# A change to a kernel

A Trainium2 kernel in Tile for eight cores. Each change is traced through the code before it is run; then its result is given, and at the end why.

## The inputs

From the reference program:

~~~python
D_MODEL = 1024
BATCH = 1
SEQ = 1024
DEPTH = 1
GLA_HEADS = 4
GLA_DK = 64
GLA_DV = 128
GLA_GATE_RANK = 16
GLA_GATE_TEMP = 16.0
GLA_CHUNK = 64
SWA_HEADS = 8
SWA_KV_HEADS = 2
SWA_HEAD_DIM = 64
SWA_WINDOW = 128
SWA_BLOCK = 128
PEER_HEADS = 8
PEER_N_KEYS = 128
PEER_N_EXPERTS = PEER_N_KEYS * PEER_N_KEYS
PEER_QUERY_DIM = 256
PEER_TOPK = 16
PEER_TOKEN_BLOCK = 128
RMS_EPS = 1e-6
GLA_QK_WIDTH = GLA_HEADS * GLA_DK
GLA_WIDTH = GLA_HEADS * GLA_DV
SWA_WIDTH = SWA_HEADS * SWA_HEAD_DIM
SWA_KV_WIDTH = SWA_KV_HEADS * SWA_HEAD_DIM
MIX_WIDTH = GLA_WIDTH + SWA_WIDTH
IN_WIDTH = 2 * GLA_QK_WIDTH + GLA_WIDTH + GLA_GATE_RANK + GLA_WIDTH + SWA_WIDTH + 2 * SWA_KV_WIDTH
kernel_name = "hymba_gla_swa_peer_adaln"
_drawn_inputs = setup_float32
def setup_float32(seed: int = 0) -> dict:
    key = jax.random.key(0)
    ks = jax.random.split(key, 24)
    f32 = jnp.float32
    n = lambda k, shape, sc: (jax.random.normal(k, shape, f32) * sc)
    gain = lambda k, shape: 1.0 + 0.02 * jax.random.normal(k, shape, f32)
    half = PEER_QUERY_DIM // 2
    return {
        "x": n(ks[0], (BATCH, SEQ, D_MODEL), 1.0),
        "c": n(ks[1], (BATCH, D_MODEL), 1.0),
        "w_ada": n(ks[2], (DEPTH, D_MODEL, 6 * D_MODEL), 0.5 * D_MODEL ** -0.5),
        "b_ada": n(ks[3], (DEPTH, 6 * D_MODEL), 0.02),
        "norm1_g": gain(ks[4], (DEPTH, D_MODEL)),
        "norm2_g": gain(ks[5], (DEPTH, D_MODEL)),
        "w_in": n(ks[6], (DEPTH, D_MODEL, IN_WIDTH), D_MODEL ** -0.5),
        "w_gla_alpha": n(ks[7], (DEPTH, GLA_GATE_RANK, GLA_QK_WIDTH), GLA_GATE_RANK ** -0.5),
        "b_gla_alpha": n(ks[8], (DEPTH, GLA_QK_WIDTH), 0.1),
        "gla_norm_g": gain(ks[9], (DEPTH, GLA_WIDTH)),
        "swa_sinks": n(ks[10], (DEPTH, SWA_HEADS), 0.5),
        "swa_norm_g": gain(ks[11], (DEPTH, SWA_WIDTH)),
        "w_out": n(ks[12], (DEPTH, MIX_WIDTH, D_MODEL), MIX_WIDTH ** -0.5),
        "w_peer_q": n(ks[13], (DEPTH, D_MODEL, PEER_HEADS * PEER_QUERY_DIM), D_MODEL ** -0.5),
        "peer_keys_1": n(ks[14], (DEPTH, PEER_N_KEYS, half), half ** -0.5),
        "peer_keys_2": n(ks[15], (DEPTH, PEER_N_KEYS, half), half ** -0.5),
        "peer_u": n(ks[16], (DEPTH, PEER_N_EXPERTS, D_MODEL), D_MODEL ** -0.5),
        "peer_v": n(ks[17], (DEPTH, PEER_N_EXPERTS, D_MODEL), 0.2),
        "final_g": gain(ks[18], (D_MODEL,)),
    }
def setup_float32(seed=0):
    import zlib
    import numpy as np
    out = dict(_drawn_inputs(seed))
    spreads = {}
    factors = {'norm1_g': 7.195,
     'norm2_g': 64.0,
     'b_gla_alpha': 8.0,
     'gla_norm_g': 22.964,
     'swa_sinks': 200.0,
     'swa_norm_g': 64.0,
     'final_g': 26.028}
    for name, (base, spread) in spreads.items():
        noise = np.random.default_rng([zlib.crc32(name.encode()), seed]).standard_normal(out[name].shape)
        drawn = base * np.exp(spread * noise) if base else spread * noise
        out[name] = __import__('jax').numpy.asarray(drawn.astype(out[name].dtype))
    for name, factor in factors.items():
        out[name] = (out[name] * factor).astype(out[name].dtype)
    return out
def setup_inputs():
    return {k: jnp.asarray(v).astype(jnp.bfloat16) for k, v in setup_float32(0).items()}
~~~

## The kernel

This version passes the check below. Parts that the changes do not touch are left out, as marked.

~~~python
import numpy as np
import concourse.bass as bass
from concourse import mybir
BF = mybir.dt.bfloat16
F32 = mybir.dt.float32
I32 = mybir.dt.int32
AF = mybir.ActivationFunctionType
OP = mybir.AluOpType
AX = mybir.AxisListType
CORES = ("core_a", "core_b", "hbm")
GROUPS = [list(range(8))]
P = 128
NEG = -3.0e38
def input_shard_spec():
    return {
        "w_ada": (None, None, CORES),
        "b_ada": (None, CORES),
        "peer_u": (None, CORES, None),
        "peer_v": (None, CORES, None),
    }
def _cand_pairs():
    return [(i, j) for i in range(16) for j in range(16) if (i + 1) * (j + 1) <= 16]
def kernel(tc, ins, outs):
    nc = tc.nc
    out = outs[0]
    A = {k: v for k, v in ins.items()}
# ... lines 27 to 40 left out
    NCAND = len(pairs)
# ... lines 42 to 45 left out
    with es:
        const = es.enter_context(tc.sbuf_pool(name="const", bufs=1))
        ps = es.enter_context(tc.psum_pool(name="ps", bufs=1))
        utp = es.enter_context(tc.sbuf_pool(name="utp", bufs=1))
        slots = es.enter_context(tc.sbuf_pool(name="slots", bufs=1, side="right"))
        def mm_tile(name="mm"):
            return ps.tile([P, 512], F32, name=name, tag="mm", bufs=3)
        def tp_tile(name="tp"):
            return ps.tile([P, 1024], BF, name=name, tag="tp", bufs=2)
        def tu_tile(dt=BF, name="tu"):
            return ps.tile([P, 1024 if dt == BF else 512], dt, name=name, tag="tu", bufs=1)
        def acc_tile(name="acc"):
            return ps.tile([P, 512], F32, name=name, tag="acc", bufs=2)
        def xchg(dst, src, repeat=None, rearrange=None):
            with tc.collective(replica_groups=GROUPS, shared_outs=[dst], sems=1) as cc:
                (recv,) = cc.sems
                inc = cc.remote_dma_broadcast_einops(dst, src, remote_sem=recv, repeat=repeat, rearrange=rearrange)
                cc.wait_inc(recv, inc, acquire=[dst])
                return cc.last_trigger
        def after(later, earlier, sync=True):
            tc.add_manual_dep(later.ins, earlier.ins.name, mybir.DependencyInfo(
                mybir.DependencyClass.Sync if sync else mybir.DependencyClass.NoSync, mybir.DependencyReason.DATA))
        nc.scalar.preload_act_table_set("natural_log_exp_and_others")
        pid = nc.sync.partition_id()
        identf = const.tile([P, P], F32, name="identf")
        nc.scalar.dma_start(out=identf[:], in_=ident_tab[:, :])
        identb = const.tile([P, P], BF, name="identb")
        nc.vector.tensor_copy(identb[:], identf[:])
        onesb = const.tile([P, P], BF, name="onesb")
        nc.vector.memset(onesb[:], 1.0)
        eps = const.tile([P, 1], F32, name="eps")
        nc.vector.memset(eps[:], 1e-6)
        cols = const.tile([P, 40], F32, name="cols")
        modc = const.tile([P, 48], F32, name="modc")
        gs1 = const.tile([P, 8], F32, name="gs1")
        gs2 = const.tile([P, 8], F32, name="gs2")
        x1T = const.tile([P, 8, P], F32, name="x1T")
        h2T = const.tile([P, 8, P], BF, name="h2T")
        UT = utp.tile([P, 16, 8, P], BF, name="UT", tag="ut")
        def rs_exp(dst, src, tmp, scale):
            nc.scalar.activation(tmp, src, AF.Ln, bias=eps[:, 0:1], scale=scale)
            nc.scalar.activation(dst, tmp, AF.Exp, scale=-0.5)
        fr = tc.sbuf_pool(name="front", bufs=1)
        front = fr.__enter__()
        crow = front.tile([8, P], BF, name="crow")
        nc.sync.dma_start(out=crow[:, :], in_=A["c"][0].rearrange("(r p) -> r p", p=P))
        wada = slots.tile([P, 8, 768], BF, name="wada", tag="ws")
        wsrc = A["w_ada"][0].rearrange("(k p) n -> p k n", p=P)
        nc.scalar.dma_start(out=wada[:, :, 0:384], in_=wsrc[:, :, 0:384])
        xn = front.tile([P, 2, 1024], BF, name="xn", tag="f4b")
# ... lines 96 to 99 left out
        rows = front.tile([14, P], BF, name="rows")
        rows2 = front.tile([18, P], BF, name="rows2")
        nc.scalar.dma_start(out=rows[0:6, :], in_=A["b_ada"][0].rearrange("(r p) -> r p", p=P))
        nc.scalar.dma_start(out=rows[6:14, :], in_=A["norm1_g"][0].rearrange("(r p) -> r p", p=P))
        for r0, nr, name in ((16, 2, "b_gla_alpha"), (0, 8, "norm2_g"), (8, 4, "gla_norm_g"), (12, 4, "swa_norm_g")):
            nc.gpsimd.dma_start(out=rows2[r0:r0 + nr, :], in_=A[name][0].rearrange("(r p) -> r p", p=P))
        win = slots.tile([P, 8, 2320], BF, name="win", tag="big")
        isrc = A["w_in"][0].rearrange("(k p) n -> p k n", p=P)
        nc.sync.dma_start(out=win[:, :, 256:512], in_=isrc[:, :, 256:512])
        dneg = front.tile([P, 256], F32, name="dneg")
        nc.sync.dma_start(out=dneg[:], in_=swa_tab[bass.ds(pid * 128, 128), :])
        pmask = front.tile([P, 8], F32, name="pmask")
        nc.sync.dma_start(out=pmask[:], in_=pm_tab[bass.ds(pid, 1), :].squeeze(0).partition_broadcast(P))
        walpha = front.tile([16, 256], BF, name="walpha")
        nc.gpsimd.dma_start(out=walpha[:], in_=A["w_gla_alpha"][0])
        causal = front.tile([P, P], F32, name="causal")
        nc.gpsimd.dma_start(out=causal[:], in_=causal_tab[:, :])
        sinkb = front.tile([P, 8], BF, name="sinkb")
        nc.gpsimd.dma_start(out=sinkb[:], in_=A["swa_sinks"][0].partition_broadcast(P))
        bias_s = front.tile([P, 8, 256], F32, name="bias_s")
# ... lines 120 to 123 left out
        sc1 = front.tile([P, 8], F32, name="sc1")
# ... lines 125 to 129 left out
        ck = front.tile([P, 8, 2], BF, name="ck")
# ... lines 131 to 141 left out
        modm = front.tile([P, 6], F32, name="modm")
# ... lines 143 to 145 left out
        modall = front.tile([P, 8, 6], F32, name="modall")
        sent = xchg(modall[:], modm[:], repeat="R p f -> S p R f")
        for a, b in ((512, 1040), (1552, 2320), (0, 256), (1040, 1552)):
            after(nc.sync.dma_start(out=win[:, :, a:b], in_=isrc[:, :, a:b]), sent)
        wout = slots.tile([P, 8, 1024], BF, name="wout", tag="ws")
        after(nc.sync.dma_start(out=wout[:], in_=A["w_out"][0].rearrange("(k p) n -> p k n", p=P)), sent)
        kn = front.tile([P, 2, P], BF, name="kn")
        after(nc.sync.dma_start(out=kn[:, 0, :], in_=A["peer_keys_1"][0]), sent)
        after(nc.sync.dma_start(out=kn[:, 1, :], in_=A["peer_keys_2"][0]), sent)
        keysT = const.tile([P, 2, P], BF, name="keysT")
        usrc = A["peer_u"][0].rearrange("(e p) (k d) -> p e k d", p=P, k=8)
        for e in range(0, 16, 4):
            after(nc.sync.dma_start(out=UT[:, e:e + 4, :, :], in_=usrc[:, e:e + 4, :, :]), sent)
        def turn_u(e):
            ups = tu_tile(name="ups")
            for k in range(8):
                nc.tensor.transpose(ups[:, 128 * k:128 * k + 128], UT[:, e, k, :], identb[:])
            for hh in range(2):
                cp = nc.scalar.copy if hh else nc.vector.tensor_copy
                cp(UT[:, e, 4 * hh:4 * hh + 4, :].rearrange("p k t -> p (k t)"), ups[:, 512 * hh:512 * hh + 512])
        sqj = front.tile([P, 2, 1024], BF, name="sqj", tag="f4a")
        rsx = front.tile([P, 2], F32, name="rsx")
        rsd = front.tile([P, 2], F32, name="rsd")
        dg = front.tile([P, 2, 2, P], BF, name="dg")
# ... lines 170 to 176 left out
        for k2 in range(4):
            xp = mm_tile("xp") if k2 < 3 else acc_tile("xp")
            for k in (2 * k2, 2 * k2 + 1):
                for t in range(2):
                    for hl in range(2):
                        nc.tensor.matmul(xp[:, 256 * (k % 2) + 128 * t:256 * (k % 2) + 128 * t + 128],
                                         xn[:, t, 128 * k:128 * k + 128], dg[:, t, hl, :], start=(hl == 0), stop=(hl == 1))
                xr.append(xp[:, 256 * (k % 2):256 * (k % 2) + 256])
        nc.vector.tensor_copy(modc[:], modall[:].rearrange("p r f -> p (r f)"))
        shift1, scale1, gate1 = modc[:, 0:8], modc[:, 8:16], modc[:, 16:24]
        shift2, scale2, gate2 = modc[:, 24:32], modc[:, 32:40], modc[:, 40:48]
        nc.vector.scalar_tensor_tensor(gs1[:], scale1, 1.0, cols[:, 8:16], OP.add, OP.mult)
        hT = front.tile([P, 8, 2, 256], BF, name="hT")
        hf = front.tile([P, 8, 256], F32, name="hf")
        for k in range(8):
            nc.scalar.activation(hT[:, k, 0, :], xr[k], AF.Identity, bias=shift1[:, k:k + 1], scale=gs1[:, k:k + 1])
            nc.vector.tensor_scalar(hf[:, k, :], xr[k], gs1[:, k:k + 1], shift1[:, k:k + 1], OP.mult, OP.add)
            (nc.gpsimd if k % 2 else nc.vector).tensor_tensor(hT[:, k, 1, :], hf[:, k, :], hT[:, k, 0, :], OP.subtract)
        rps2 = tp_tile("rps2")
        nc.tensor.transpose(rps2[:, 0:18], rows2[:, :], identb[0:18, 0:18])
        nc.vector.tensor_copy(cols[:, 16:34], rps2[:, 0:18])
        nc.vector.scalar_tensor_tensor(gs2[:], scale2, 1.0, cols[:, 16:24], OP.add, OP.mult)
        xT = front.tile([P, 8, P], BF, name="xT")
        xps = tp_tile("xps")
        for k in range(8):
            nc.tensor.transpose(xps[:, 128 * k:128 * k + 128], xn[:, 1, 128 * k:128 * k + 128], identb[:])
        nc.vector.tensor_copy(xT[:].rearrange("p k t -> p (k t)"), xps[:])
        for h in range(8):
            nc.gpsimd.tensor_scalar(bias_s[:, h, :], dneg[:], float(2.0 ** -(h + 1)), None, OP.mult)
        OWN = slice(128, 256)
        def projT(dst, lhs, tok):
            n = 0
            for k in range(8):
                for s in range(2):
                    nc.tensor.matmul(dst, lhs(k), hT[:, k, s, tok], start=(n == 0), stop=(n == 15))
                    n += 1
        def proj(dst, a, b, tok, parts=2):
            n = 0
            for k in range(8):
                for s in range(parts):
                    nc.tensor.matmul(dst, hT[:, k, s, tok], win[:, k, a:b], start=(n == 0), stop=(n == 8 * parts - 1))
                    n += 1
        pK = mm_tile("pK")
        for p in range(2):
            projT(pK[:, 128 * p:128 * p + 128], lambda k, p=p: win[:, k, 256 + 128 * p:384 + 128 * p], OWN)
        pA = mm_tile("pA")
        projT(pA[0:16, 0:128], lambda k: win[:, k, 1024:1040], OWN)
        aT = front.tile([16, P], F32, name="aT")
        nc.vector.tensor_copy(aT[:], pA[0:16, 0:128])
        walf = front.tile([16, 256], F32, name="walf")
        nc.vector.tensor_copy(walf[:], walpha[:])
        pZ = acc_tile("pZ")
        for p in range(2):
            nc.tensor.matmul(pZ[:, 128 * p:128 * p + 128], walf[:, 128 * p:128 * p + 128], aT[:], start=True, stop=True)
        kT = front.tile([P, 2, P], F32, name="kT")
        nc.vector.tensor_copy(kT[:].rearrange("p a b -> p (a b)"), pK[:, 0:256])
        za = front.tile([P, 2, P], F32, name="za")
        zm = front.tile([P, 2, P], F32, name="zm")
# ... lines 235 to 241 left out
        cs = front.tile([P, 2, P], F32, name="cs")
        onesf = front.tile([P, P], F32, name="onesf")
        nc.vector.memset(onesf[:], 1.0)
        for p in range(2):
            nc.vector.tensor_tensor_scan(cs[:, p, :], onesf[:], zm[:, p, :], 0.0, OP.mult, OP.add)
        pV = mm_tile("pV")
        proj(pV[:], 512, 1024, OWN)
        vg = front.tile([P, 512], F32, name="vg")
        nc.scalar.copy(vg[:], pV[:])
        pay = front.tile([P, 260], F32, name="pay")
        nc.vector.tensor_copy(pay[:, 256:258], cs[:, :, 127])
        nc.vector.memset(pay[:, 258:260], 0.0)
        last = front.tile([P, 2], F32, name="last")
        nc.vector.tensor_scalar(last[:], cs[:, :, 127], 1.0 / 16, None, OP.mult)
        kh = front.tile([P, 2, P], F32, name="kh")
# ... lines 257 to 259 left out
        pKh = acc_tile("pKh")
        for p in range(2):
            nc.tensor.transpose(pKh[:, 128 * p:128 * p + 128], kh[:, p, :], identf[:])
        khT = front.tile([P, 256], F32, name="khT")
        nc.vector.tensor_copy(khT[:], pKh[:, 0:256])
        for p in range(2):
            pS = acc_tile("pS")
            nc.tensor.matmul(pS[:, 0:256], khT[:, 128 * p:128 * p + 128], vg[:, 256 * p:256 * p + 256], start=True, stop=True)
            nc.vector.tensor_copy(pay[0:64, 128 * p:128 * p + 128], pS[0:64, 0:128])
            nc.vector.tensor_copy(pay[64:128, 128 * p:128 * p + 128], pS[64:128, 128:256])
        allst = front.tile([P, 8, 260], F32, name="allst")
        xchg(allst[:], pay[:], repeat="R p f -> S p R f")
        qsp = front.tile([P, 8, P], F32, name="qsp")
        nc.gpsimd.memset(qsp[:], 0.0)
        pQ = mm_tile("pQ")
        for j in range(4):
            projT(pQ[:, 128 * j:128 * j + 128],
                  lambda k, j=j: win[:, k, 1552 + 128 * j:1680 + 128 * j], OWN)
        pqv = pQ[:].rearrange("p (j t) -> p j t", t=P)
        qspv = qsp[:].rearrange("p (g j u) t -> p g u j t", g=2, u=2)
        for g in range(2):
            for u in range(2):
                nc.scalar.activation(qspv[64 * g:64 * g + 64, g, u], pqv[64 * u:64 * u + 64, 2 * g:2 * g + 2], AF.Copy, scale=0.125)
        pKs = mm_tile("pKs")
        projT(pKs[:, 0:256], lambda k: win[:, k, 2064:2192], slice(0, 256))
        ksT = front.tile([P, 256], F32, name="ksT")
        nc.vector.tensor_copy(ksT[:], pKs[:, 0:256])
        sink = front.tile([P, 8], F32, name="sink")
        nc.vector.tensor_copy(sink[:], sinkb[:])
        scs = bias_s
        mx = front.tile([P, 8], F32, name="mx")
        for hp in range(4):
            pSc = mm_tile("pSc")
            for u in range(2):
                h = 2 * hp + u
                nc.tensor.matmul(pSc[:, 256 * u:256 * u + 256], qsp[:, h, :], ksT[:], start=True, stop=True)
            for u in range(2):
                h = 2 * hp + u
                nc.vector.tensor_tensor_reduce(scs[:, h, :], pSc[:, 256 * u:256 * u + 256], bias_s[:, h, :], 1.0, NEG,
                                               OP.add, OP.max, mx[:, h:h + 1])
        pQg = acc_tile("pQg")
        for p in range(2):
            projT(pQg[:, 128 * p:128 + 128 * p], lambda k, p=p: win[:, k, 128 * p:128 + 128 * p], OWN)
        qT = front.tile([P, 2, P], F32, name="qT")
        nc.scalar.activation(qT[:].rearrange("p a b -> p (a b)"), pQg[:, 0:256], AF.Copy, scale=0.125)
        bm = front.tile([P, 2, 8], F32, name="bm")
        nc.vector.tensor_tensor(bm[:], allst[:, :, 256:258].rearrange("p r a -> p a r"),
                                pmask[:].unsqueeze(1).to_broadcast([P, 2, 8]), OP.mult)
        pr = front.tile([P, 2, 8], F32, name="pr")
        for p in range(2):
            nc.vector.tensor_tensor_scan(pr[:, p, :], onesf[:, 0:8], bm[:, p, :], 0.0, OP.mult, OP.add)
        wst = front.tile([P, 2, 8], F32, name="wst")
# ... lines 312 to 314 left out
        state = front.tile([P, 2, P], F32, name="state")
# ... lines 316 to 323 left out
        vs = front.tile([P, 256], BF, name="vs")
# ... lines 325 to 327 left out
        rg = front.tile([P, 512], F32, name="rg")
        sil = front.tile([P, 512], F32, name="sil")
        nc.vector.tensor_tensor(mx[:], mx[:], sink[:], OP.max)
        nmx = front.tile([P, 8], F32, name="nmx")
        nc.vector.tensor_scalar(nmx[:], mx[:], -1.0, None, OP.mult)
        esink = front.tile([P, 8], F32, name="esink")
        nc.vector.tensor_add(esink[:], sink[:], nmx[:])
        nc.scalar.activation(esink[:], esink[:], AF.Exp)
        pexp = front.tile([P, 8, 256], BF, name="pexp", tag="f4a")
        den = front.tile([P, 8], F32, name="den")
# ... lines 338 to 341 left out
        pT = front.tile([P, 16, P], BF, name="pT", tag="f4b")
# ... lines 343 to 354 left out
        osw = front.tile([P, 8, 64], F32, name="osw")
        nc.vector.tensor_tensor(osw[:], pO[:].rearrange("p (h d) -> p h d", d=64),
                                den[:].unsqueeze(2).to_broadcast([P, 8, 64]), OP.mult)
        junk = front.tile([P, 512], F32, name="junk")
        sss = front.tile([P, 1], F32, name="sss")
        nc.scalar.activation(junk[:], osw[:].rearrange("p a b -> p (a b)"), AF.Square, accum_out=sss[:])
        rss = front.tile([P, 1], F32, name="rss")
        rs_exp(rss[:], sss[:], sss[:], 1.0 / 512)
        mixo = front.tile([P, 1024], BF, name="mixo")
# ... lines 364 to 366 left out
        nc.scalar.activation(sil[:], sil[:], AF.Exp)
        nc.scalar.activation(sil[:], sil[:], AF.Ln, bias=1.0)
        nc.scalar.activation(sil[:], sil[:], AF.Exp, scale=-1.0)
        nc.gpsimd.tensor_mul(sil[:], sil[:], rg[:])
        mid = cs[:].rearrange("p a (i t) -> p a i t", t=32)[:, :, :, 15]
        qi = front.tile([P, 2, 4, 32], F32, name="qi")
# ... lines 373 to 376 left out
        qpad = front.tile([P, 2, 2, P], F32, name="qpad")
        qbp = front.tile([P, 2, 2, P], F32, name="qbp")
        nc.gpsimd.memset(qpad[:], 0.0)
        nc.gpsimd.memset(qbp[:], 0.0)
        qe = front.tile([P, 2, P], F32, name="qe")
# ... lines 382 to 386 left out
        ki = front.tile([P, 2, 4, P], F32, name="ki")
# ... lines 388 to 397 left out
        at = front.tile([P, 4, P], F32, name="at")
# ... lines 399 to 409 left out
        ssg = front.tile([P, 4], F32, name="ssg")
        rsg = front.tile([P, 4], F32, name="rsg")
# ... lines 412 to 417 left out
        oT = front.tile([P, 8, P], BF, name="oT")
# ... lines 419 to 425 left out
        sq2 = front.tile([P, 8, P], BF, name="sq2")
        xg = front.tile([P, 8, P], F32, name="xg", tag="f4a")
        for jj in range(2):
# ... lines 429 to 443 left out
        rs2 = front.tile([P, P], F32, name="rs2")
        rs2t = front.tile([P, P], F32, name="rs2t")
        rs_exp(rs2[:], ss2[:, 0:128], rs2t[:], 1.0 / 1024)
        ht = front.tile([P, 8, P], F32, name="ht", tag="f4b")
# ... lines 448 to 455 left out
        wq = slots.tile([P, 8, 2048], BF, name="wq", tag="big")
# ... lines 457 to 459 left out
        fr.__exit__(None, None, None)
        b2 = es.enter_context(tc.sbuf_pool(name="back", bufs=1, reuse_waits="tile"))
        h2all = b2.tile([P, 8, 8, P], BF, name="h2all")
        xchg(h2all[:], h2T[:], repeat="R p k t -> S p R k t")
        iota_i = b2.tile([P, P], I32, name="iota_i")
        nc.gpsimd.iota(iota_i[:], pattern=[[1, P]], base=0, channel_multiplier=0)
        iotab = b2.tile([P, P], BF, name="iotab")
        nc.gpsimd.iota(iotab[:], pattern=[[1, P]], base=0, channel_multiplier=0, allow_small_or_imprecise_dtypes=True)
        rank2 = b2.tile([P, 16, 16], BF, name="rank2")
        nc.gpsimd.iota(rank2[:], pattern=[[1, 16], [0, 16]], base=0, channel_multiplier=0, allow_small_or_imprecise_dtypes=True)
        codei = b2.tile([P, NCAND], I32, name="codei")
        nc.scalar.dma_start(out=codei[:], in_=code_tab[0].partition_broadcast(P))
        qTp = b2.tile([P, 16, P], BF, name="qTp", tag="r4")
        pk = b2.tile([P, 16, P], F32, name="pk", tag="r8")
        def q_group(g):
            pq = mm_tile("pq")
            for c4 in range(4):
                c = 4 * g + c4
                for k in range(8):
                    nc.tensor.matmul(pq[:, 128 * c4:128 * c4 + 128], wq[:, k, 128 * c:128 * c + 128], h2T[:, k, :],
                                     start=(k == 0), stop=(k == 7))
            nc.scalar.copy(qTp[:, 4 * g:4 * g + 4, :].rearrange("p a b -> p (a b)"), pq[:])
        def s_group(g):
            psc = acc_tile("psc")
            for c4 in range(4):
                c = 4 * g + c4
                nc.tensor.matmul(psc[:, 128 * c4:128 * c4 + 128], qTp[:, c, :], keysT[:, c % 2, :], start=True, stop=True)
            nc.vector.scalar_tensor_tensor(pk[:, 4 * g:4 * g + 4, :].bitcast(I32),
                                           psc[:].rearrange("p (a b) -> p a b", b=P).bitcast(I32), -128,
                                           iota_i[:].unsqueeze(1).to_broadcast([P, 4, P]), OP.bitwise_and, OP.bitwise_or)
# ... lines 490 to 494 left out
        v = b2.tile([P, 16, 16], F32, name="v")
        for c in range(16):
            tmpv = b2.tile([P, P], F32, name="tmpv", tag="tmpv", bufs=2)
# ... lines 498 to 500 left out
        ixi = b2.tile([P, 16, 16], I32, name="ixi")
        nc.vector.tensor_scalar(ixi[:], v[:].bitcast(I32), 127, None, OP.bitwise_and)
        vv = v[:].rearrange("p (h s) i -> p h s i", s=2)
        cand = b2.tile([P, 8, NCAND], F32, name="cand")
        pos = 0
        for i0, i1, nj in ((0, 1, 16), (1, 2, 8), (2, 3, 5), (3, 4, 4), (4, 5, 3), (5, 8, 2), (8, 16, 1)):
# ... lines 507 to 513 left out
        sel = b2.tile([P, 8, 16], F32, name="sel")
        for h in range(8):
            tmpc = b2.tile([P, NCAND], F32, name="tmpc", tag="tmpc", bufs=2)
# ... lines 517 to 519 left out
        rij = b2.tile([P, 2, 8, 16], I32, name="rij")
# ... lines 521 to 523 left out
        rijb = b2.tile([P, 2, 8, 16], BF, name="rijb")
        nc.vector.tensor_copy(rijb[:], rij[:])
        ge = b2.tile([P, 8, 16], F32, name="ge")
        nc.vector.tensor_tensor(ge[:], sel[:], sel[:, :, 0:1].to_broadcast([P, 8, 16]), OP.subtract)
        nc.scalar.activation(ge[:], ge[:], AF.Exp)
        gsum = b2.tile([P, 8], F32, name="gsum")
# ... lines 530 to 532 left out
        ixd = b2.tile([P, 2, 8, 16, 2], BF, name="ixd")
        for d in range(2):
            nc.vector.tensor_copy(ixd[:, :, :, :, d], ixi[:].rearrange("p (h s) i -> p s h i", s=2))
        ee = b2.tile([P, 2, 8, 16], F32, name="ee")
        ohs = b2.tile([P, 2, 8, 16, 16], BF, name="ohs", tag="r8b")
# ... lines 538 to 550 left out
        egT = b2.tile([P, 3, P, 2], BF, name="egT")
# ... lines 552 to 555 left out
        for ch in range(4):
            gsend = slots.tile([P, 8, 16, 32], BF, name="gsend", tag="gs", bufs=1)
            gv = gsend[:].rearrange("p s e t -> p (s e) t")
            o12 = []
            for s in range(2):
                o = b2.tile([P, 32, 64, 2], BF, name="o12", tag=("r8", "r8b")[s])
                nc.vector.tensor_tensor(o[:], iotab[:].rearrange("p (e d) -> p e d", d=2).unsqueeze(1).to_broadcast([P, 32, 64, 2]),
                                        egT[:, s, 32 * ch:32 * ch + 32, :].unsqueeze(2).to_broadcast([P, 32, 64, 2]), OP.is_equal)
                o12.append(o)
            nc.vector.tensor_tensor(o12[0][:], o12[0][:],
                                    egT[:, 2, 32 * ch:32 * ch + 32, :].unsqueeze(2).to_broadcast([P, 32, 64, 2]), OP.mult)
            for q4 in range(8):
                pg = acc_tile("pg")
# ... lines 569 to 573 left out
            gr = b2.tile([P, 8, 16, 32], BF, name="gr", tag="gr", bufs=3)
            xchg(gr[:], gsend[:], rearrange="R p S e t -> S p R e t")
            Gr.append(gr)
        GA = b2.tile([P, 2, 16, 8, 64], BF, name="GA")
        for hf in range(2):
            for e in range(16):
                pu = mm_tile("pu")
                for k in range(8):
                    nc.tensor.matmul(pu[:], UT[:, e, k, :], h2all[:, :, k, 64 * hf:64 * hf + 64],
                                     start=(k == 0), stop=(k == 7))
                lastgelu = nc.scalar.activation(GA[:, hf, e].rearrange("p r t -> p (r t)"), pu[:], AF.Gelu)
        for ch in range(4):
            for r in range(8):
                w = GA[:, ch // 2, :, r, 32 * (ch % 2):32 * (ch % 2) + 32]
                nc.vector.tensor_tensor(w, w, Gr[ch][:, r, :, :], OP.mult)
        V = slots.tile([P, 16, 1024], BF, name="V", tag="big")
        vsrc = A["peer_v"][0].rearrange("(e p) d -> p e d", p=P)
        for s in range(4):
            nc.sync.dma_start(out=V[:, 4 * s:4 * s + 4, :], in_=vsrc[:, 4 * s:4 * s + 4, :])
        fgb = b2.tile([P, 1024], BF, name="fgb")
        nc.sync.dma_start(out=fgb[:], in_=A["final_g"][:].partition_broadcast(P))
        pp = utp.tile([P, 2, 2, 2, 8, 4, 64], BF, name="pp", tag="ut")
        warmed = nc.scalar.preload_act_table_set("natural_log_exp_and_others")
        after(warmed, lastgelu, sync=False)
        for hf in range(2):
            fin = []
            for jj in range(2):
                po = pp[:, 0, hf, jj]
                for j4 in range(4):
                    j = 4 * jj + j4
                    pd = mm_tile("pd")
                    for e in range(16):
                        nc.tensor.matmul(pd[:], V[:, e, 128 * j:128 * j + 128], GA[:, hf, e].rearrange("p r t -> p (r t)"),
                                         start=(e == 0), stop=(e == 15))
                    nc.scalar.activation(po[:, :, j4, :], pd[:].rearrange("p (r t) -> p r t", t=64), AF.Copy, scale=gate2[:, j:j + 1])
                prr = pp[:, 1, hf, jj]
                xchg(prr, po, rearrange="R p S j t -> S p R j t")
                pf = acc_tile("pf")
                for j4 in range(4):
                    j = 4 * jj + j4
                    nc.tensor.matmul(pf[0:64, 128 * j4:128 * j4 + 128], x1T[:, j, 64 * hf:64 * hf + 64], identf[:],
                                     start=(j4 == 0), stop=False, skip_group_check=True)
                for j4 in range(4):
                    for r in range(8):
                        nc.tensor.matmul(pf[0:64, 128 * j4:128 * j4 + 128], prr[:, r, j4, :], identb[:], start=False,
                                         stop=(r == 7), skip_group_check=True)
                fin.append(pf)
            fo = b2.tile([64, 1024], BF, name="fo", tag="r4")
            fs = b2.tile([64, 2], F32, name="fs", tag="fs")
            for jj in range(2):
                nc.scalar.activation(fo[:, 512 * jj:512 * jj + 512], fin[jj][0:64, :], AF.Square, accum_out=fs[:, jj:jj + 1])
            f1 = b2.tile([64, 1], F32, name="f1", tag="f1")
            nc.vector.tensor_add(f1[:], fs[:, 0:1], fs[:, 1:2])
            nc.scalar.activation(f1[:], f1[:], AF.Ln, bias=eps[0:64, 0:1], scale=1.0 / 1024)
            nc.scalar.activation(f1[:], f1[:], AF.Exp, scale=-0.5)
            for jj in range(2):
                nc.vector.scalar_tensor_tensor(fo[:, 512 * jj:512 * jj + 512], fin[jj][0:64, :], f1[:, 0:1],
                                               fgb[0:64, 512 * jj:512 * jj + 512], OP.mult, OP.mult)
            foall = slots.tile([64, 8, 1024], BF, name="foall", tag="ws")
            xchg(foall[:], fo[:], repeat="R p f -> S p R f")
            nc.sync.dma_start(out=out[0].rearrange("(r u t) d -> u t r d", r=8, u=2)[hf], in_=foall[:])
~~~

## The check

Each version is built for the chip and then run in the instruction-level simulator with its race detector on. The run must end, and the outputs must be finite and agree with the reference within bounds. A version can fail by a data race, a semaphore race, a deadlock, NaN or inf, wrong values, a read of memory that it has not written, or a refusal by the build. The simulator fills memory that was never written with NaN and refuses most reads of bytes that still belong to an earlier tile. Tile gives a tile its slot at its first write; tiles of one tag take their slots in the order in which the code first writes them, while other ready work may be reordered; a deadlock over slots is found when the kernel is built.

## Change 1, to the kernel above

~~~diff
--- before.py
+++ after.py
@@ -49,11 +49,11 @@
         utp = es.enter_context(tc.sbuf_pool(name="utp", bufs=1))
         slots = es.enter_context(tc.sbuf_pool(name="slots", bufs=1, side="right"))
         def mm_tile(name="mm"):
-            return ps.tile([P, 512], F32, name=name, tag="mm", bufs=3)
+            return ps.tile([P, 512], F32, name=name, tag="mm", bufs=2)
         def tp_tile(name="tp"):
             return ps.tile([P, 1024], BF, name=name, tag="tp", bufs=2)
         def tu_tile(dt=BF, name="tu"):
-            return ps.tile([P, 1024 if dt == BF else 512], dt, name=name, tag="tu", bufs=1)
+            return ps.tile([P, 1024 if dt == BF else 512], dt, name=name, tag="tu", bufs=2)
         def acc_tile(name="acc"):
             return ps.tile([P, 512], F32, name=name, tag="acc", bufs=2)
         def xchg(dst, src, repeat=None, rearrange=None):
@@ -105,7 +105,8 @@
             nc.gpsimd.dma_start(out=rows2[r0:r0 + nr, :], in_=A[name][0].rearrange("(r p) -> r p", p=P))
         win = slots.tile([P, 8, 2320], BF, name="win", tag="big")
         isrc = A["w_in"][0].rearrange("(k p) n -> p k n", p=P)
-        nc.sync.dma_start(out=win[:, :, 256:512], in_=isrc[:, :, 256:512])
+        nc.sync.dma_start(out=win[:, :, 2064:2192], in_=isrc[:, :, 2064:2192])
+        nc.sync.dma_start(out=win[:, :, 1552:1808], in_=isrc[:, :, 1552:1808])
         dneg = front.tile([P, 256], F32, name="dneg")
         nc.sync.dma_start(out=dneg[:], in_=swa_tab[bass.ds(pid * 128, 128), :])
         pmask = front.tile([P, 8], F32, name="pmask")
@@ -145,7 +146,7 @@
         nc.vector.tensor_tensor(modm[:], mv[:, :, 1], modm[:], OP.add)
         modall = front.tile([P, 8, 6], F32, name="modall")
         sent = xchg(modall[:], modm[:], repeat="R p f -> S p R f")
-        for a, b in ((512, 1040), (1552, 2320), (0, 256), (1040, 1552)):
+        for a, b in ((1808, 2064), (256, 1040), (2192, 2320), (0, 256), (1040, 1552)):
             after(nc.sync.dma_start(out=win[:, :, a:b], in_=isrc[:, :, a:b]), sent)
         wout = slots.tile([P, 8, 1024], BF, name="wout", tag="ws")
         after(nc.sync.dma_start(out=wout[:], in_=A["w_out"][0].rearrange("(k p) n -> p k n", p=P)), sent)
@@ -154,8 +155,7 @@
         after(nc.sync.dma_start(out=kn[:, 1, :], in_=A["peer_keys_2"][0]), sent)
         keysT = const.tile([P, 2, P], BF, name="keysT")
         usrc = A["peer_u"][0].rearrange("(e p) (k d) -> p e k d", p=P, k=8)
-        for e in range(0, 16, 4):
-            after(nc.sync.dma_start(out=UT[:, e:e + 4, :, :], in_=usrc[:, e:e + 4, :, :]), sent)
+        after(nc.sync.dma_start(out=UT[:, 0:4, :, :], in_=usrc[:, 0:4, :, :]), sent)
         def turn_u(e):
             ups = tu_tile(name="ups")
             for k in range(8):
@@ -175,14 +175,14 @@
             nc.vector.scalar_tensor_tensor(dg[:, t, 1, :], identf[:], rsd[:, t:t + 1], dg[:, t, 0, :], OP.mult, OP.subtract)
         xr = []
         for k2 in range(4):
-            xp = mm_tile("xp") if k2 < 3 else acc_tile("xp")
+            xp = mm_tile("xp") if k2 < 2 else tu_tile(F32, "xp")
             for k in (2 * k2, 2 * k2 + 1):
                 for t in range(2):
                     for hl in range(2):
                         nc.tensor.matmul(xp[:, 256 * (k % 2) + 128 * t:256 * (k % 2) + 128 * t + 128],
                                          xn[:, t, 128 * k:128 * k + 128], dg[:, t, hl, :], start=(hl == 0), stop=(hl == 1))
                 xr.append(xp[:, 256 * (k % 2):256 * (k % 2) + 256])
-        nc.vector.tensor_copy(modc[:], modall[:].rearrange("p r f -> p (r f)"))
+        modin = nc.vector.tensor_copy(modc[:], modall[:].rearrange("p r f -> p (r f)"))
         shift1, scale1, gate1 = modc[:, 0:8], modc[:, 8:16], modc[:, 16:24]
         shift2, scale2, gate2 = modc[:, 24:32], modc[:, 32:40], modc[:, 40:48]
         nc.vector.scalar_tensor_tensor(gs1[:], scale1, 1.0, cols[:, 8:16], OP.add, OP.mult)
@@ -191,18 +191,9 @@
         for k in range(8):
             nc.scalar.activation(hT[:, k, 0, :], xr[k], AF.Identity, bias=shift1[:, k:k + 1], scale=gs1[:, k:k + 1])
             nc.vector.tensor_scalar(hf[:, k, :], xr[k], gs1[:, k:k + 1], shift1[:, k:k + 1], OP.mult, OP.add)
-            (nc.gpsimd if k % 2 else nc.vector).tensor_tensor(hT[:, k, 1, :], hf[:, k, :], hT[:, k, 0, :], OP.subtract)
-        rps2 = tp_tile("rps2")
-        nc.tensor.transpose(rps2[:, 0:18], rows2[:, :], identb[0:18, 0:18])
-        nc.vector.tensor_copy(cols[:, 16:34], rps2[:, 0:18])
-        nc.vector.scalar_tensor_tensor(gs2[:], scale2, 1.0, cols[:, 16:24], OP.add, OP.mult)
-        xT = front.tile([P, 8, P], BF, name="xT")
-        xps = tp_tile("xps")
-        for k in range(8):
-            nc.tensor.transpose(xps[:, 128 * k:128 * k + 128], xn[:, 1, 128 * k:128 * k + 128], identb[:])
-        nc.vector.tensor_copy(xT[:].rearrange("p k t -> p (k t)"), xps[:])
+            hlast = (nc.gpsimd if k % 2 else nc.vector).tensor_tensor(hT[:, k, 1, :], hf[:, k, :], hT[:, k, 0, :], OP.subtract)
         for h in range(8):
-            nc.gpsimd.tensor_scalar(bias_s[:, h, :], dneg[:], float(2.0 ** -(h + 1)), None, OP.mult)
+            after(nc.vector.tensor_scalar(bias_s[:, h, :], dneg[:], float(2.0 ** -(h + 1)), None, OP.mult), modin, sync=False)
         OWN = slice(128, 256)
         def projT(dst, lhs, tok):
             n = 0
@@ -216,59 +207,6 @@
                 for s in range(parts):
                     nc.tensor.matmul(dst, hT[:, k, s, tok], win[:, k, a:b], start=(n == 0), stop=(n == 8 * parts - 1))
                     n += 1
-        pK = mm_tile("pK")
-        for p in range(2):
-            projT(pK[:, 128 * p:128 * p + 128], lambda k, p=p: win[:, k, 256 + 128 * p:384 + 128 * p], OWN)
-        pA = mm_tile("pA")
-        projT(pA[0:16, 0:128], lambda k: win[:, k, 1024:1040], OWN)
-        aT = front.tile([16, P], F32, name="aT")
-        nc.vector.tensor_copy(aT[:], pA[0:16, 0:128])
-        walf = front.tile([16, 256], F32, name="walf")
-        nc.vector.tensor_copy(walf[:], walpha[:])
-        pZ = acc_tile("pZ")
-        for p in range(2):
-            nc.tensor.matmul(pZ[:, 128 * p:128 * p + 128], walf[:, 128 * p:128 * p + 128], aT[:], start=True, stop=True)
-        kT = front.tile([P, 2, P], F32, name="kT")
-        nc.vector.tensor_copy(kT[:].rearrange("p a b -> p (a b)"), pK[:, 0:256])
-        za = front.tile([P, 2, P], F32, name="za")
-        zm = front.tile([P, 2, P], F32, name="zm")
-        for p in range(2):
-            bcol = cols[:, 32 + p:33 + p]
-            nc.scalar.activation(za[:, p, :], pZ[:, 128 * p:128 * p + 128], AF.Abs, bias=bcol)
-            nc.vector.tensor_scalar(zm[:, p, :], pZ[:, 128 * p:128 * p + 128], bcol, 0.0, OP.add, OP.min)
-        nc.scalar.activation(za[:], za[:], AF.Exp, scale=-1.0)
-        nc.scalar.activation(za[:], za[:], AF.Ln, bias=1.0)
-        nc.vector.tensor_sub(zm[:], zm[:], za[:])
-        cs = front.tile([P, 2, P], F32, name="cs")
-        onesf = front.tile([P, P], F32, name="onesf")
-        nc.vector.memset(onesf[:], 1.0)
-        for p in range(2):
-            nc.vector.tensor_tensor_scan(cs[:, p, :], onesf[:], zm[:, p, :], 0.0, OP.mult, OP.add)
-        pV = mm_tile("pV")
-        proj(pV[:], 512, 1024, OWN)
-        vg = front.tile([P, 512], F32, name="vg")
-        nc.scalar.copy(vg[:], pV[:])
-        pay = front.tile([P, 260], F32, name="pay")
-        nc.vector.tensor_copy(pay[:, 256:258], cs[:, :, 127])
-        nc.vector.memset(pay[:, 258:260], 0.0)
-        last = front.tile([P, 2], F32, name="last")
-        nc.vector.tensor_scalar(last[:], cs[:, :, 127], 1.0 / 16, None, OP.mult)
-        kh = front.tile([P, 2, P], F32, name="kh")
-        for p in range(2):
-            nc.scalar.activation(kh[:, p, :], cs[:, p, :], AF.Exp, bias=last[:, p:p + 1], scale=-1.0 / 16)
-        nc.vector.tensor_mul(kh[:], kh[:], kT[:])
-        pKh = acc_tile("pKh")
-        for p in range(2):
-            nc.tensor.transpose(pKh[:, 128 * p:128 * p + 128], kh[:, p, :], identf[:])
-        khT = front.tile([P, 256], F32, name="khT")
-        nc.vector.tensor_copy(khT[:], pKh[:, 0:256])
-        for p in range(2):
-            pS = acc_tile("pS")
-            nc.tensor.matmul(pS[:, 0:256], khT[:, 128 * p:128 * p + 128], vg[:, 256 * p:256 * p + 256], start=True, stop=True)
-            nc.vector.tensor_copy(pay[0:64, 128 * p:128 * p + 128], pS[0:64, 0:128])
-            nc.vector.tensor_copy(pay[64:128, 128 * p:128 * p + 128], pS[64:128, 128:256])
-        allst = front.tile([P, 8, 260], F32, name="allst")
-        xchg(allst[:], pay[:], repeat="R p f -> S p R f")
         qsp = front.tile([P, 8, P], F32, name="qsp")
         nc.gpsimd.memset(qsp[:], 0.0)
         pQ = mm_tile("pQ")
@@ -285,11 +223,39 @@
         ksT = front.tile([P, 256], F32, name="ksT")
         nc.vector.tensor_copy(ksT[:], pKs[:, 0:256])
         sink = front.tile([P, 8], F32, name="sink")
-        nc.vector.tensor_copy(sink[:], sinkb[:])
+        after(nc.vector.tensor_copy(sink[:], sinkb[:]), modin, sync=False)
+        pK = mm_tile("pK")
+        for p in range(2):
+            projT(pK[:, 128 * p:128 * p + 128], lambda k, p=p: win[:, k, 256 + 128 * p:384 + 128 * p], OWN)
+        pA = mm_tile("pA")
+        projT(pA[0:16, 0:128], lambda k: win[:, k, 1024:1040], OWN)
+        aT = front.tile([16, P], F32, name="aT")
+        nc.vector.tensor_copy(aT[:], pA[0:16, 0:128])
+        walf = front.tile([16, 256], F32, name="walf")
+        after(nc.vector.tensor_copy(walf[:], walpha[:]), modin, sync=False)
+        pZ = acc_tile("pZ")
+        for p in range(2):
+            nc.tensor.matmul(pZ[:, 128 * p:128 * p + 128], walf[:, 128 * p:128 * p + 128], aT[:], start=True, stop=True)
+        kT = front.tile([P, 2, P], F32, name="kT")
+        nc.vector.tensor_copy(kT[:].rearrange("p a b -> p (a b)"), pK[:, 0:256])
+        za = front.tile([P, 2, P], F32, name="za")
+        zm = front.tile([P, 2, P], F32, name="zm")
+        for p in range(2):
+            bcol = cols[:, 32 + p:33 + p]
+            nc.scalar.activation(za[:, p, :], pZ[:, 128 * p:128 * p + 128], AF.Abs, bias=bcol)
+            nc.vector.tensor_scalar(zm[:, p, :], pZ[:, 128 * p:128 * p + 128], bcol, 0.0, OP.add, OP.min)
+        nc.scalar.activation(za[:], za[:], AF.Exp, scale=-1.0)
+        nc.scalar.activation(za[:], za[:], AF.Ln, bias=1.0)
+        nc.vector.tensor_sub(zm[:], zm[:], za[:])
+        cs = front.tile([P, 2, P], F32, name="cs")
+        onesf = front.tile([P, P], F32, name="onesf")
+        nc.vector.memset(onesf[:], 1.0)
+        for p in range(2):
+            nc.vector.tensor_tensor_scan(cs[:, p, :], onesf[:], zm[:, p, :], 0.0, OP.mult, OP.add)
         scs = bias_s
         mx = front.tile([P, 8], F32, name="mx")
         for hp in range(4):
-            pSc = mm_tile("pSc")
+            pSc = tu_tile(F32, "pSc")
             for u in range(2):
                 h = 2 * hp + u
                 nc.tensor.matmul(pSc[:, 256 * u:256 * u + 256], qsp[:, h, :], ksT[:], start=True, stop=True)
@@ -297,6 +263,42 @@
                 h = 2 * hp + u
                 nc.vector.tensor_tensor_reduce(scs[:, h, :], pSc[:, 256 * u:256 * u + 256], bias_s[:, h, :], 1.0, NEG,
                                                OP.add, OP.max, mx[:, h:h + 1])
+        rps2 = tp_tile("rps2")
+        after(nc.tensor.transpose(rps2[:, 0:18], rows2[:, :], identb[0:18, 0:18]), hlast, sync=False)
+        nc.vector.tensor_copy(cols[:, 16:34], rps2[:, 0:18])
+        nc.vector.scalar_tensor_tensor(gs2[:], scale2, 1.0, cols[:, 16:24], OP.add, OP.mult)
+        xT = front.tile([P, 8, P], BF, name="xT")
+        xps = tp_tile("xps")
+        for k in range(8):
+            after(nc.tensor.transpose(xps[:, 128 * k:128 * k + 128], xn[:, 1, 128 * k:128 * k + 128], identb[:]), hlast, sync=False)
+        nc.vector.tensor_copy(xT[:].rearrange("p k t -> p (k t)"), xps[:])
+        pV = mm_tile("pV")
+        proj(pV[:], 512, 1024, OWN)
+        vg = front.tile([P, 512], F32, name="vg")
+        nc.scalar.copy(vg[:], pV[:])
+        pay = front.tile([P, 260], F32, name="pay")
+        nc.vector.tensor_copy(pay[:, 256:258], cs[:, :, 127])
+        nc.vector.memset(pay[:, 258:260], 0.0)
+        last = front.tile([P, 2], F32, name="last")
+        nc.vector.tensor_scalar(last[:], cs[:, :, 127], 1.0 / 16, None, OP.mult)
+        kh = front.tile([P, 2, P], F32, name="kh")
+        for p in range(2):
+            nc.scalar.activation(kh[:, p, :], cs[:, p, :], AF.Exp, bias=last[:, p:p + 1], scale=-1.0 / 16)
+        nc.vector.tensor_mul(kh[:], kh[:], kT[:])
+        pKh = acc_tile("pKh")
+        for p in range(2):
+            nc.tensor.transpose(pKh[:, 128 * p:128 * p + 128], kh[:, p, :], identf[:])
+        khT = front.tile([P, 256], F32, name="khT")
+        nc.vector.tensor_copy(khT[:], pKh[:, 0:256])
+        for p in range(2):
+            pS = acc_tile("pS")
+            nc.tensor.matmul(pS[:, 0:256], khT[:, 128 * p:128 * p + 128], vg[:, 256 * p:256 * p + 256], start=True, stop=True)
+            nc.vector.tensor_copy(pay[0:64, 128 * p:128 * p + 128], pS[0:64, 0:128])
+            nc.vector.tensor_copy(pay[64:128, 128 * p:128 * p + 128], pS[64:128, 128:256])
+        allst = front.tile([P, 8, 260], F32, name="allst")
+        sent2 = xchg(allst[:], pay[:], repeat="R p f -> S p R f")
+        for e in (4, 8, 12):
+            after(nc.sync.dma_start(out=UT[:, e:e + 4, :, :], in_=usrc[:, e:e + 4, :, :]), sent2)
         pQg = acc_tile("pQg")
         for p in range(2):
             projT(pQg[:, 128 * p:128 + 128 * p], lambda k, p=p: win[:, k, 128 * p:128 + 128 * p], OWN)
@@ -367,7 +369,7 @@
         nc.scalar.activation(sil[:], sil[:], AF.Exp)
         nc.scalar.activation(sil[:], sil[:], AF.Ln, bias=1.0)
         nc.scalar.activation(sil[:], sil[:], AF.Exp, scale=-1.0)
-        nc.gpsimd.tensor_mul(sil[:], sil[:], rg[:])
+        nc.vector.tensor_mul(sil[:], sil[:], rg[:])
         mid = cs[:].rearrange("p a (i t) -> p a i t", t=32)[:, :, :, 15]
         qi = front.tile([P, 2, 4, 32], F32, name="qi")
         nc.gpsimd.tensor_tensor(qi[:], cs[:].rearrange("p a (i t) -> p a i t", t=32),
@@ -556,13 +558,15 @@
         for ch in range(4):
             gsend = slots.tile([P, 8, 16, 32], BF, name="gsend", tag="gs", bufs=1)
             gv = gsend[:].rearrange("p s e t -> p (s e) t")
-            o12 = []
-            for s in range(2):
-                o = b2.tile([P, 32, 64, 2], BF, name="o12", tag=("r8", "r8b")[s])
-                nc.vector.tensor_tensor(o[:], iotab[:].rearrange("p (e d) -> p e d", d=2).unsqueeze(1).to_broadcast([P, 32, 64, 2]),
-                                        egT[:, s, 32 * ch:32 * ch + 32, :].unsqueeze(2).to_broadcast([P, 32, 64, 2]), OP.is_equal)
-                o12.append(o)
-            nc.vector.tensor_tensor(o12[0][:], o12[0][:],
+            if ch % 2:
+                oo = slots.tile([P, 2, 32, 64, 2], BF, name="oo", tag="ws")
+                o12 = [oo[:, 0], oo[:, 1]]
+            else:
+                o12 = [b2.tile([P, 32, 64, 2], BF, name="o12", tag=("r8", "r8b")[t])[:] for t in range(2)]
+            for t in range(2):
+                nc.vector.tensor_tensor(o12[t], iotab[:].rearrange("p (e d) -> p e d", d=2).unsqueeze(1).to_broadcast([P, 32, 64, 2]),
+                                        egT[:, t, 32 * ch:32 * ch + 32, :].unsqueeze(2).to_broadcast([P, 32, 64, 2]), OP.is_equal)
+            nc.vector.tensor_tensor(o12[0], o12[0],
                                     egT[:, 2, 32 * ch:32 * ch + 32, :].unsqueeze(2).to_broadcast([P, 32, 64, 2]), OP.mult)
             for q4 in range(8):
                 pg = acc_tile("pg")
@@ -574,17 +578,17 @@
             gr = b2.tile([P, 8, 16, 32], BF, name="gr", tag="gr", bufs=3)
             xchg(gr[:], gsend[:], rearrange="R p S e t -> S p R e t")
             Gr.append(gr)
-        GA = b2.tile([P, 2, 16, 8, 64], BF, name="GA")
+        GA = b2.tile([P, 16, 8, P], BF, name="GA")
         for hf in range(2):
             for e in range(16):
                 pu = mm_tile("pu")
                 for k in range(8):
                     nc.tensor.matmul(pu[:], UT[:, e, k, :], h2all[:, :, k, 64 * hf:64 * hf + 64],
                                      start=(k == 0), stop=(k == 7))
-                lastgelu = nc.scalar.activation(GA[:, hf, e].rearrange("p r t -> p (r t)"), pu[:], AF.Gelu)
+                lastgelu = nc.scalar.activation(GA[:, e, :, 64 * hf:64 * hf + 64], pu[:].rearrange("p (r t) -> p r t", t=64), AF.Gelu)
         for ch in range(4):
             for r in range(8):
-                w = GA[:, ch // 2, :, r, 32 * (ch % 2):32 * (ch % 2) + 32]
+                w = GA[:, :, r, 32 * ch:32 * ch + 32]
                 nc.vector.tensor_tensor(w, w, Gr[ch][:, r, :, :], OP.mult)
         V = slots.tile([P, 16, 1024], BF, name="V", tag="big")
         vsrc = A["peer_v"][0].rearrange("(e p) d -> p e d", p=P)
@@ -592,43 +596,45 @@
             nc.sync.dma_start(out=V[:, 4 * s:4 * s + 4, :], in_=vsrc[:, 4 * s:4 * s + 4, :])
         fgb = b2.tile([P, 1024], BF, name="fgb")
         nc.sync.dma_start(out=fgb[:], in_=A["final_g"][:].partition_broadcast(P))
-        pp = utp.tile([P, 2, 2, 2, 8, 4, 64], BF, name="pp", tag="ut")
         warmed = nc.scalar.preload_act_table_set("natural_log_exp_and_others")
         after(warmed, lastgelu, sync=False)
-        for hf in range(2):
-            fin = []
+        oview = out[0].rearrange("(r t) d -> t r d", r=8)
+        pp = utp.tile([P, 2, 64 * P], BF, name="pp", tag="ut")
+        for t0, nt, parts in ((0, 64, (4, 4)), (64, 32, (4, 4)), (96, 32, (4, 2, 2))):
+            tk = slice(t0, t0 + nt)
+            fin = [acc_tile("pf") for _ in range(2)]
+            fs = b2.tile([64, 4], F32, name="fs", tag="fs", bufs=2)
+            fo = b2.tile([64, 1024], BF, name="fo", tag="r4")
+            j0 = 0
+            for n, nj in enumerate(parts):
+                pv = pp[:, 0, 64 * t0 + 8 * nt * j0:64 * t0 + 8 * nt * (j0 + nj)].rearrange("p (r j t) -> p r j t", r=8, j=nj)
+                prr = pp[:, 1, 64 * t0 + 8 * nt * j0:64 * t0 + 8 * nt * (j0 + nj)].rearrange("p (r j t) -> p r j t", r=8, j=nj)
+                for j in range(j0, j0 + nj):
+                    pd = mm_tile("pd")
+                    pdv = pd[:, 0:8 * nt]
+                    for e in range(16):
+                        nc.tensor.matmul(pdv, V[:, e, 128 * j:128 * j + 128], GA[:, e, :, tk], start=(e == 0), stop=(e == 15))
+                    nc.scalar.activation(pv[:, :, j - j0, :], pdv.rearrange("p (r t) -> p r t", t=nt), AF.Copy, scale=gate2[:, j:j + 1])
+                xchg(prr, pv, rearrange="R p S j t -> S p R j t")
+                sm = b2.tile([P, 4, 4, nt], F32, name="sm", tag=("r8", "r8b")[n % 2])
+                smv = sm[:].rearrange("p a j t -> p (a j t)")[:, 0:4 * nj * nt].rearrange("p (a j t) -> p a j t", a=4, j=nj)
+                nc.vector.tensor_tensor(smv, prr[:, 0:4], prr[:, 4:8], OP.add)
+                nc.vector.tensor_tensor(smv[:, 0:2], smv[:, 0:2], smv[:, 2:4], OP.add)
+                nc.vector.tensor_tensor(smv[:, 0], smv[:, 0], smv[:, 1], OP.add)
+                nc.vector.tensor_tensor(smv[:, 0], smv[:, 0], x1T[:, j0:j0 + nj, tk], OP.add)
+                f0 = 128 * (j0 % 4)
+                fp = fin[j0 // 4]
+                for j in range(nj):
+                    nc.tensor.transpose(fp[0:nt, f0 + 128 * j:f0 + 128 * j + 128], smv[:, 0, j, :], identf[:])
+                nc.scalar.activation(fo[0:nt, 128 * j0:128 * (j0 + nj)], fp[0:nt, f0:f0 + 128 * nj], AF.Square, accum_out=fs[0:nt, n:n + 1])
+                j0 += nj
+            f1 = b2.tile([64, 1], F32, name="f1", tag="f1", bufs=2)
+            nc.vector.tensor_reduce(f1[0:nt, :], fs[0:nt, 0:len(parts)], AX.X, OP.add)
+            nc.scalar.activation(f1[0:nt, :], f1[0:nt, :], AF.Ln, bias=eps[0:nt, 0:1], scale=1.0 / 1024)
+            nc.scalar.activation(f1[0:nt, :], f1[0:nt, :], AF.Exp, scale=-0.5)
             for jj in range(2):
-                po = pp[:, 0, hf, jj]
-                for j4 in range(4):
-                    j = 4 * jj + j4
-                    pd = mm_tile("pd")
-                    for e in range(16):
-                        nc.tensor.matmul(pd[:], V[:, e, 128 * j:128 * j + 128], GA[:, hf, e].rearrange("p r t -> p (r t)"),
-                                         start=(e == 0), stop=(e == 15))
-                    nc.scalar.activation(po[:, :, j4, :], pd[:].rearrange("p (r t) -> p r t", t=64), AF.Copy, scale=gate2[:, j:j + 1])
-                prr = pp[:, 1, hf, jj]
-                xchg(prr, po, rearrange="R p S j t -> S p R j t")
-                pf = acc_tile("pf")
-                for j4 in range(4):
-                    j = 4 * jj + j4
-                    nc.tensor.matmul(pf[0:64, 128 * j4:128 * j4 + 128], x1T[:, j, 64 * hf:64 * hf + 64], identf[:],
-                                     start=(j4 == 0), stop=False, skip_group_check=True)
-                for j4 in range(4):
-                    for r in range(8):
-                        nc.tensor.matmul(pf[0:64, 128 * j4:128 * j4 + 128], prr[:, r, j4, :], identb[:], start=False,
-                                         stop=(r == 7), skip_group_check=True)
-                fin.append(pf)
-            fo = b2.tile([64, 1024], BF, name="fo", tag="r4")
-            fs = b2.tile([64, 2], F32, name="fs", tag="fs")
-            for jj in range(2):
-                nc.scalar.activation(fo[:, 512 * jj:512 * jj + 512], fin[jj][0:64, :], AF.Square, accum_out=fs[:, jj:jj + 1])
-            f1 = b2.tile([64, 1], F32, name="f1", tag="f1")
-            nc.vector.tensor_add(f1[:], fs[:, 0:1], fs[:, 1:2])
-            nc.scalar.activation(f1[:], f1[:], AF.Ln, bias=eps[0:64, 0:1], scale=1.0 / 1024)
-            nc.scalar.activation(f1[:], f1[:], AF.Exp, scale=-0.5)
-            for jj in range(2):
-                nc.vector.scalar_tensor_tensor(fo[:, 512 * jj:512 * jj + 512], fin[jj][0:64, :], f1[:, 0:1],
-                                               fgb[0:64, 512 * jj:512 * jj + 512], OP.mult, OP.mult)
+                nc.vector.scalar_tensor_tensor(fo[0:nt, 512 * jj:512 * jj + 512], fin[jj][0:nt, :], f1[0:nt, 0:1],
+                                               fgb[0:nt, 512 * jj:512 * jj + 512], OP.mult, OP.mult)
             foall = slots.tile([64, 8, 1024], BF, name="foall", tag="ws")
-            xchg(foall[:], fo[:], repeat="R p f -> S p R f")
-            nc.sync.dma_start(out=out[0].rearrange("(r u t) d -> u t r d", r=8, u=2)[hf], in_=foall[:])
+            xchg(foall[0:nt], fo[0:nt], repeat="R p f -> S p R f")
+            nc.sync.dma_start(out=oview[tk], in_=foall[0:nt])
~~~

### Trace

1. The diff in order, without judgement.
   - `mm` goes from 3 to 2 buffers and `tu` from 1 to 2. Early `win` loads become 2064:2192 and 1552:1808.
   - The later `win` list becomes five ranges after `sent`. Only `UT[:, 0:4]` is loaded after `sent`; e = 4, 8, 12 load after `sent2`.
   - `xp` uses `mm` for k2 < 2, then `tu`. `modin` and `hlast` are named. `bias_s` scaling moves to the Vector engine.
   - `rps2`, `xT` and the K, alpha, V, `pay` and `allst` blocks move. The query block comes first, then `pK`..`cs`, then `pSc` (now tag `tu`), then `rps2`/`xps`, then `pV`..`allst`.
   - The `sil` multiply moves from GpSimd to Vector.
   - `o12` uses `oo` in tag `ws` on odd chunks.
   - `GA` becomes `[P, 16, 8, P]`.
   - The tail is redone with three token ranges, `sm` sums in tags `r8`/`r8b`, transposes into `pf`, and smaller exchanges.

2. PSUM banks. Before, 3 + 2 + 1 + 2 = 8; after, 2 + 2 + 2 + 2 = 8. The Trainium skill's PSUM page gives 8 banks of 2 KiB per partition. `tu_tile(F32)` is 512 × 4 = 2048 bytes and `tu_tile(BF)` is 1024 × 2 = 2048. The total fits.

3. Could `xp` starve? Four tiles are live at once until the `hT` loop: k2 = 0, 1 take the two `mm` slots and k2 = 2, 3 the two `tu` slots. The `hT` loop reads `xr[0]`..`xr[7]` and needs no further PSUM tile. `pQ` and `pKs` then take `mm`, and `pSc` takes `tu`. Each waits only on earlier readers, so no cycle forms here.

4. `win` coverage: 0:256, 256:1040, 1040:1552, 1552:1808, 1808:2064, 2064:2192, 2192:2320. These abut, with no gap up to 2320. The first reader, `pQ`, takes 1552 + 128j to 1680 + 128j, so for j = 3 it ends at 2064, which the first and third of these loads supply. `pKs` reads 2064:2192. All columns have a writer earlier in the code.

5. `UT`: blocks 0..3 are loaded after `sent`, 4..15 after `sent2`, both earlier in the text than the `pu` loop. The calls of `turn_u` are in lines left out. The left-out part before `xr` only has room for the `dg` setup, and nothing printed places a call ahead of the loads.

6. Moved block: which bytes does `pK`..`cs` read, and who wrote them? `aT`, `walf`, `pZ` and `kT` are written within the block, and `walpha` and `hT` before it. The remaining operand is `bcol = cols[:, 32 + p:33 + p]`, used by `nc.scalar.activation(za[:, p, :], ..., AF.Abs, bias=bcol)` and by `nc.vector.tensor_scalar(zm[:, p, :], ..., bcol, 0.0, OP.add, OP.min)`. For p = 0 that is column 32, for p = 1 column 33.

7. Who writes columns 32 and 33? The printed writer is `nc.vector.tensor_copy(cols[:, 16:34], rps2[:, 0:18])`. Row 16 of `rows2` receives `b_gla_alpha` by `(16, 2, "b_gla_alpha")`, so column 16 + 16 = 32 holds its first row and column 33 its second. In the old text this copy stood before `pK`. In the new text it stands after the four `pSc` trips, hence after both `bcol` reads.

8. Could another line fill them? `rows` has 14 rows: six of `b_ada` and eight of `norm1_g`. `gs1` takes `cols[:, 8:16]`, the eight of `norm1_g`. Lines 131 to 141 are left out, but the kernel needs the gate bias in 32:34 and the `rps2` copy is what brings it. There is no memset of `cols` in the printed text, and `cols` comes from the `const` pool with one buffer.

9. Could the scheduler put the copy first? Tile derives dependencies from the order in which accesses are traced. A read traced before a write makes the write wait for the read (WAR). The copy is therefore held behind both `bcol` reads, and the reordering of ready work cannot rescue it. The added NoSync edge, `rps2` transposes after `hlast`, does not place the copy ahead either. On every schedule the Abs activation reads bytes that were never written, which the simulator holds as NaN. `za`, `zm`, `cs` and then `pay` would carry it on.

10. `gs2` and `xT` also moved. `gs2` follows the copy directly, and its consumer is the later normalisation. `xT` needs only `xn`. These close.

11. `oo`: 2 × 32 × 64 × 2 × 2 bytes = 16 KiB, the size of `wout` and `foall` in the same tag. Chunk 1 follows `wout`, chunk 3 follows chunk 1, and `foall` follows chunk 3. Entries of `o12` are now access patterns, and the readers of lines 569 to 573 are left out.

12. `GA`: gelu at hf writes `64 * hf`..`+64` of the token dimension; the product for ch reads `32 * ch`..`+32`. Chunk 0 lies in 0:64 and chunk 3 is 96:128 in 64:128. The indexing agrees.

13. Tail. `pp` ranges: t0 = 0 gives 0:4096, t0 = 64 gives 4096:6144, and t0 = 96 gives 6144:8192 in pieces of 1024, 512 and 512. They are disjoint and end at 64 × 128. `fs` columns written equal `len(parts)`, 2, 2, 3. `sm` at nt = 64 is 4 × 4 × 64 × 4 = 4096 bytes, below the 8 KiB of `pk`. The transposes output `[nt, 128]` fp32 at disjoint columns, and nothing accumulates there. `oview[tk]` is `[nt, 8, 1024]`, like `foall[0:nt]`.

14. The `sil` multiply and the `bias_s` scaling move to Vector, with SBUF operands from partition 0; both are legal there.

15. Weighing: the tail, slots and banks hold as far as printed. The one certain fault is the `bcol` read of `cols[:, 32:34]` ahead of its only printed writer, and it arises in the front, before any of the later places. The forecast is a read of memory never written; the NaN that would follow is its consequence.

Verdict before the run: it reads memory that it has not written, or goes out of bounds (chance of passing: 4 in 100).

### Result

The version read memory that it had not written, or went out of bounds.

~~~text
concourse.bass_interp.WorkerFailure: Worker process crashed during simulation: 1 (exit code 1), 3 (exit code 1), 5 (exit code 1), 6 (exit code 1), 8 (exit code 1)
Worker 1 raised RuntimeError: Attempt to read data for sbuf tensor cols_117 (id: 10) accessed memory that's uninitialized
(The other workers' errors are in this exception's `raised`, and on stderr.)
~~~

## Trying a fix

Steps 6 to 9 found this. The message's `cols_117` is the tile `cols`, read uninitialized on worker 1: `bcol` takes columns 32 and 33, whose printed writer `cols[:, 16:34]` now comes later. A repair must trace that writer before the `bcol` loop.

~~~diff
--- before.py
+++ after.py
@@ -241,4 +241,7 @@
         za = front.tile([P, 2, P], F32, name="za")
         zm = front.tile([P, 2, P], F32, name="zm")
+        rps2 = tp_tile("rps2")
+        after(nc.tensor.transpose(rps2[:, 0:18], rows2[:, :], identb[0:18, 0:18]), hlast, sync=False)
+        nc.vector.tensor_copy(cols[:, 16:34], rps2[:, 0:18])
         for p in range(2):
             bcol = cols[:, 32 + p:33 + p]
@@ -264,7 +267,4 @@
                 nc.vector.tensor_tensor_reduce(scs[:, h, :], pSc[:, 256 * u:256 * u + 256], bias_s[:, h, :], 1.0, NEG,
                                                OP.add, OP.max, mx[:, h:h + 1])
-        rps2 = tp_tile("rps2")
-        after(nc.tensor.transpose(rps2[:, 0:18], rows2[:, :], identb[0:18, 0:18]), hlast, sync=False)
-        nc.vector.tensor_copy(cols[:, 16:34], rps2[:, 0:18])
         nc.vector.scalar_tensor_tensor(gs2[:], scale2, 1.0, cols[:, 16:24], OP.add, OP.mult)
         xT = front.tile([P, 8, P], BF, name="xT")
~~~

The copy now precedes both `bcol` reads in the code, so each read waits for it. `rps2` still comes before `xps` in tag `tp`, no PSUM bank is added, and `hlast` is already bound. `gs2` still follows the copy. The remaining risk is a fault that this one hid: the readers of `o12` and the calls of `turn_u` are left out, and the new tail has not yet run. Chance of passing: 85 in 100.

The patched version passed the check.

The run confirms that placing the `cols[:, 16:34]` copy before the `bcol` reads ends the failure; the patched version was not run on a chip. The patch cures the fault, for the reads now wait for real data. It gives up only the late place of the `rps2` transpose and its copy; `gs2` and `xT` stay where the change put them. No second printed place needs the same mending.

## Why change 1 failed

Rule, from the check: a version can fail by a read of memory that it has not written, so SBUF bytes such as these bias columns may be read only after a write to them. Tile takes dependencies from the order of the code, so a writer placed below its reader waits for that reader. Before the change, the `rps2` block stood above `pK`, and that order alone protected these reads. By the code, a chip would add whatever bytes those columns held as the gate bias, so it would be harmed too (not run).

The trace in hindsight. The forecast was right, and the cause is the one found: steps 6 to 9 decide it, with the column count of step 7 and the write-after-read order of step 9.

Step 4 is false in "the first and third of these loads supply": `pQ` reads 1552:2064, which 1552:1808 and 1808:2064 supply, the second and third in the diff's order. Step 10's "needs only `xn`" is false too: the `xT` transposes also read `identb[:]`. Step 6's "The remaining operand" is false as a count: the block also reads `win`, which step 4 covers, and `za`, `zm` and `onesf`, which it writes itself first. Step 1's "smaller exchanges" holds only for the second and third token ranges: the first still sends 8 × 4 × 64 values per partition in each partial-sum exchange, as before. None of these touches the finding.

Steps 5, 8, 10 and 11 lean on left-out lines: the `turn_u` calls, the filling of `cols` below 16, the use of `gs2` and the readers of `o12`. The patched version keeps the tail, slots, banks and `oo` unchanged and passes, which settles those doubts for the simulator only.

To carry over. When a block is moved past another, list each slice that the overtaking block reads, down to the columns of a shared tile such as `cols`, and check that its writer still stands earlier in the code.
